# A change to a kernel

A Trainium2 kernel in raw Bass. Each change is traced through the code before it is run; then its result is given, and at the end why.

## The inputs

From the reference program:

~~~python
D_MODEL = 1024
BATCH = 1
SEQ = 256
DEPTH = 2
HEAD_DIM = 64
MIX_WIDTH = D_MODEL
GROUP_WIDTH = MIX_WIDTH // 2
N_HEADS = GROUP_WIDTH // HEAD_DIM
CONV_WIDTH = 31
MOBA_BLOCK = 256
MOBA_TOPK = 3
MOBA_Q_CHUNK = 32
NSA_KV_HEADS = 2
NSA_KV_WIDTH = NSA_KV_HEADS * HEAD_DIM
NSA_CMP_LEN = 32
NSA_CMP_STRIDE = 16
NSA_CMP_HIDDEN = 256
NSA_SEL_BLOCK = 64
NSA_TOPN = 16
NSA_WINDOW = 512
NSA_Q_CHUNK = 64
NSA_FORCE = 1e4
SWA_KV_HEADS = 2
SWA_KV_WIDTH = SWA_KV_HEADS * HEAD_DIM
SWA_WINDOW = 128
BAND_Q_BLOCK = 128
EPS = 1e-6
NEG = -1e30
TINY = 1e-30
EVEN_SIZES = (GROUP_WIDTH, GROUP_WIDTH, GROUP_WIDTH, GROUP_WIDTH, GROUP_WIDTH, GROUP_WIDTH, GROUP_WIDTH)
ODD_SIZES = (GROUP_WIDTH, NSA_KV_WIDTH, NSA_KV_WIDTH, NSA_KV_WIDTH, NSA_KV_WIDTH, NSA_KV_WIDTH,
             NSA_KV_WIDTH, 3 * N_HEADS, GROUP_WIDTH, GROUP_WIDTH, SWA_KV_WIDTH, SWA_KV_WIDTH, GROUP_WIDTH)
EVEN_IN = sum(EVEN_SIZES)
ODD_IN = sum(ODD_SIZES)
DEPTH_2 = 1
RET_HEADS = 4
RET_DK = 256
def setup_inputs(seed=0):
    out = dict(first_inputs(seed))
    for name, value in second_inputs(seed + 1).items():
        if name != "x":
            out[name + "_2"] = value
    return out
def setup_inputs(seed=0):
    import zlib
    import numpy as np
    out = dict(_drawn_inputs(seed))
    spreads = {}
    factors = {'norm_g': 4.363,
     'a_conv_b': 3.586,
     'a_ln_g': 8.0,
     'a_ln_b': 8.0,
     'b_qnorm_g': 8.0,
     'b_knorm_g': 8.0,
     'c_qnorm_g': 8.0,
     'c_knorm_cmp_g': 8.0,
     'c_knorm_slc_g': 8.0,
     'c_knorm_win_g': 8.0,
     'c_pos_k': 8.0,
     'c_pos_v': 35.793,
     'c_k_b1': 8.0,
     'c_k_b2': 37.169,
     'c_v_b1': 35.309,
     'c_v_b2': 22.521,
     'd_qnorm_g': 8.0,
     'd_knorm_g': 8.0,
     'd_sinks': 41.216,
     'norm1_g_2': 5.464,
     'ret_gn_g_2': 37.312,
     'ret_gn_b_2': 36.731,
     'norm2_g_2': 17.156,
     'norm_f_g_2': 24.008,
     'rel_bias_2': 27.355}
    for name, (base, spread) in spreads.items():
        noise = np.random.default_rng([zlib.crc32(name.encode()), seed]).standard_normal(out[name].shape)
        drawn = base * np.exp(spread * noise) if base else spread * noise
        out[name] = jnp.asarray(drawn.astype(out[name].dtype))
    for name, factor in factors.items():
        out[name] = (out[name] * factor).astype(out[name].dtype)
    return out
~~~

## The kernel

This version passes the check below. Parts that the changes do not touch are left out, as marked.

~~~python
import numpy as np
import concourse.bass as bass
from concourse import mybir
from contextlib import ExitStack
F32 = mybir.dt.float32
F32R = mybir.dt.float32r
ALU = mybir.AluOpType
ACT = mybir.ActivationFunctionType
AX = mybir.AxisListType
P = 128
S = 256
TT = S // P
D = 1024
KD = D // P
GW = 512
HD = 64
NH = 8
TAPS = 31
# ... lines 19 to 24 left out
UNIT = 2048
NRAW = 4
NHI = 3
NPP = 3
PADW = S + TAPS - 1
# ... lines 30 to 32 left out
HROW = 32
ARENA = 18568
EV = dict(uv=0, ug=512, za=1024, bq=1536, bk=2048, bv=2560, zb=3072)
OD = dict(qc=0, zc=1304, qd=1816, zd=2584)
OD_ONE = dict(kcvc=((512, 256),), kskw=((768, P), (1024, P)), vsvw=((896, P), (1152, P)), vdgt=((2456, P), (1280, 24)),
              kd=((2328, P),))
IN2 = dict(rq=0, rk=1024, rv=2048, rg=4096, ga=10752, gb=11776)
IN2_ATT = 6144
PAIRED = ("qc0", "qc1", "qd0", "qd1", "zc0", "zc1", "zd0", "zd1")
RET_FILL = [x for g in range(AG) for x in ([f"aq{g}_{i}" for i in range(2)], [f"ak{g}_{i}" for i in range(2)])] + \
# ... lines 43 to 50 stand in the diff
BRANCHES = ["wr0"] + [f"wa{i}" for i in range(4)] + [f"wr{i}" for i in range(1, 4)]
def fills_of(fill):
    return list(dict.fromkeys(x.split(".")[0] for items in fill for x in items if x != "/" and x[1] != ":"))
def late(items):
    return [x for x in items if x[:2] == "L:"]
def prompt(items):
    return [x[2:] for x in items if x[:2] == "E:"]
def around(items):
    at = items.index("/") if "/" in items else len(items)
    return items[:at], items[at + 1:]
def group_plan():
    own = lambda names: [(n, [n]) for n in names]
    parts_of = lambda n: [f"{n}a", f"{n}b"] if n[:2] == "ad" else [] if n == "modA" else [n]
    out = own(["uv0", "ug0", "uv1", "ug1"]) + [(f"dl{g}", []) for g in range(AG)]
# ... lines 65 to 73 left out
    rows = lambda n: [(n, [f"{n}a"]), (f"{n}:0", [f"{n}b"]), (f"{n}:1", [f"{n}b"])]
# ... lines 75 to 84 left out
PLAN = group_plan()
GROUPS = [g for g, _ in PLAN]
GROUP_AT = {n: i for i, n in enumerate(GROUPS)}
UNITS_OF = dict(PLAN)
WEIGHTS = list(dict.fromkeys(u for _, us in PLAN for u in us))
WEIGHT_AT = {n: i for i, n in enumerate(WEIGHTS)}
# ... lines 91 to 97 stand in the diff
        b = min(range(2 if g in TWO else NPP), key=lambda x: last.get(x, -1))
        bank[g], uses[g] = b, count.get(b, 0)
        last[b], count[b] = n, uses[g] + 1
    return bank, uses
BANK_OF, USES = take_banks()
def last_in(b, group):
    return [g for g in BANKED[:FILL_AT[group]] if BANK_OF[g] == b][-1]
SPLIT = [u for u in WEIGHTS[WEIGHT_AT["rq0"]:] if u[:2] != "ad"]
SPLIT_AT = {n: i for i, n in enumerate(SPLIT)}
# ... lines 107 to 112 left out
def take_slots(units, slots_of):
    at, before, last = [], [], {}
    for n, u in enumerate(units):
        at.append(min(slots_of(n, u), key=lambda x: last.get(x, -1)))
# ... lines 117 to 120 left out
EARLY = [NRAW + 2 + i for i in range(3)]
ALONE = {u: NRAW + 5 + i for i, u in enumerate(("ad9a", "ad9b", "ad10a", "ad10b", "ad11a", "ad11b"))}
def raw_slots_of(n, u):
    if u in ALONE:
        return [ALONE[u]]
    if u in SPLIT_AT:
        return range(NRAW + sum(n >= WEIGHT_AT[start] for start in RAW_MORE))
    return EARLY if n >= WEIGHT_AT["wo1_0"] else [*range(NRAW), *EARLY]
# ... lines 129 to 135 stand in the diff
            LOADS.remove(_u)
        LOADS.insert(LOADS.index(_before), _u)
def loads_after():
    out, most = {}, -1
    for u in LOADS:
        before = RAW_BEFORE[WEIGHT_AT[u]]
        if before is not None:
            most = max(most, LAST_READ[WEIGHTS[before]])
        elif u in ALONE:
            most = max(most, GROUP_AT["wr3" if u[2] == "1" else "wo1_0"])
        elif u in RAW_MORE:
# ... lines 147 to 150 left out
def raw_target(n):
    return 16 * RAW_AT[:n + 1].count(RAW_AT[n])
# ... lines 153 to 161 left out
ONES_AT = CONV_AT + 4 * TAPS
IDENT_AT = ONES_AT + P
SINKS_AT = IDENT_AT + P
EPS_AT = SINKS_AT + NH
N_COLS = EPS_AT + 1
# ... lines 167 to 202 left out
def mixer_kernel(nc, a, out):
    ctx = ExitStack()
    with ctx:
        sems = {}
        def sem(name):
            if name not in sems:
                sems[name] = ctx.enter_context(nc.semaphore(name))
            return sems[name]
        def sb(name, shape, dt=F32):
            return ctx.enter_context(nc.sbuf_tensor(name, shape, dt))
        def over(name, under, at, shape):
            return nc.alloc_sbuf_tensor_at(name, shape, F32R, offset=nc.lookup_mloc(under).addr + 4 * at)
        def cut(ap, n):
            return ap.rearrange("p (k n) -> p k n", n=n)
# ... lines 217 to 221 left out
        xT = sb("xT", [P, KD, S])
        parts = sb("parts", [P, 2, KD, S], F32R)
        h32 = nc.alloc_sbuf_tensor_at("h32", [P, KD, S], F32, offset=nc.lookup_mloc(parts).addr)
        wide = sb("wide", [P, KD * S])
        cols = sb("cols", [P, N_COLS])
# ... lines 227 to 237 left out
        rstd = sb("rstd", [P, 512])
        q_rstd = sb("q_rstd", [P, 3, 2, 8])
        stat = sb("stat", [P, 3, 20])
        bn = sb("bn", [P, 2, 10])
        tmp = sb("tmp", [P, 2, 512])
        arena = sb("arena", [P, ARENA])
        ones, ident, sinks, eps = (cols[:, at:at + n] for at, n in ((ONES_AT, P), (IDENT_AT, P), (SINKS_AT, NH), (EPS_AT, 1)))
        at = np.cumsum([0] + list(SMALL.values())).tolist()
        halves, kw2, vw2, vb2, rel = (small[:, at[i]:at[i + 1]] for i in range(len(SMALL)))
        kw2, vw2, vb2, rel = cut(kw2, 2 * HD), cut(vw2, HD), vb2[0:NCMP], rel[0:32]
        def place(at, *shape):
# ... lines 249 to 251 left out
            if len(shape) == 2:
                return cut(v, shape[1])
            if len(shape) == 3:
                return v.rearrange("p (a b c) -> p a b c", b=shape[1], c=shape[2])
            return v
        alibi = place(0, NH, S)
        swa = place(2048, NH, S)
        ada_cols = place(11904, 6 * D // HROW)
        silu_c = place(11520, KD, 32)
# ... lines 261 to 272 stand in the diff
        vs, vw, vd = place(L + 2816, 2, P), place(L + 3072, 2, P), place(L + 3328, 2, P)
        gates = place(L + 3584, 2, 24)
        kcn = place(L + 3632, 2 * NCMP)
        vcn = place(L + 3664, P)
        yT1 = place(L + 4232, KD, S)
        kcv = cut(wide[:, 0:512], S)
        pairs = wide[:, 512:1536].rearrange("p (v g t) -> p v g t", v=2, g=2)
        hid_row = cut(wide[:, 1536:2048], 2 * P)
# ... lines 281 to 299 left out
        raw_slots = [raw[:, i] for i in range(NRAW)] + [probT[:, 0:UNIT], arena[:, 16384:16384 + UNIT]] + \
# ... lines 301 to 321 left out
        st = ctx.enter_context(nc.psum_tensor("sums", [P, 512], F32))
        sc = [ctx.enter_context(nc.psum_tensor(f"scores{i}", [P, 512], F32)) for i in range(2)]
# ... lines 324 to 327 left out
        raw_in = [sem(f"raw_in{i}") for i in range(NRAW + 2 + len(EARLY) + len(ALONE))]
# ... lines 329 to 331 left out
        first_in, setup_in = sem("first_in"), sem("setup_in")
        x_in = [sem("x_in0"), sem("x_in1")]
        const_in, rot_in = sem("const_in"), sem("rot_in")
        h_full, h_hi, h_ready = sem("h_full"), sem("h_hi"), sem("h_ready")
        stream_sq = sem("stream_sq")
        norm_sq, norm_sum = sem("norm_sq"), sem("norm_sum")
        norm_var, norm_sqrt, norm_done = sem("norm_var"), sem("norm_sqrt"), sem("norm_done")
        sc_ready, sc_free = sem("sc_ready"), sem("sc_free")
        mx_ready, exp_done, p_ready = sem("mx_ready"), sem("exp_done"), sem("p_ready")
# ... lines 341 to 343 left out
        def col(name, k=0, n=1):
            return cols[:, COL_AT[name][0] + k:COL_AT[name][0] + k + n]
# ... lines 346 to 350 left out
        def evacuated(name):
            return bank_free[BANK_OF[name]], USES[name] + 1
        def free_of(name):
            return bank_free[BANK_OF[name]]
        def squares_of(name, k):
            return 4 * STREAM[name] + (k if name == "xf" else k // 2) + 1
        def norms_before(name):
            return sum(n not in STREAM for n in NORMS[:NORM_AT[name]])
        def rstd_of(name):
            if name in K_NORMS:
                return rstd[:, 320 + 8 * K_NORMS.index(name):][:, 0:8]
            if name in STREAM:
                return stream_rstd
# ... lines 364 to 368 left out
        class Steps:
            def __init__(self, eng, name):
                self.eng, self.sem, self.n = eng, sem(name), 0
            def did(self, ins):
                ins.then_inc(self.sem, 1)
                self.n += 1
            def settle(self):
                self.eng.wait_ge(self.sem, self.n)
# ... lines 377 to 385 stand in the diff
                    sp.wait_ge(proj_ready, LAST_READ[WEIGHTS[before]] + 1)
                elif u[:3] == "ad9":
                    sp.wait_ge(po_free, STEPS_TO["d"])
                elif u[:3] == "ad1":
                    sp.wait_ge(proj_ready, GROUP_AT["wr3"] + 1)
                elif u == RAW_MORE[0]:
                    sp.wait_ge(po_free, STEPS_TO["a"])
                elif u == RAW_MORE[1]:
                    sp.wait_ge(proj_ready, GROUP_AT["wr3"] + 1)
                size = int(np.prod(unit_shape(u)))
                sp.dma_start(raw_slots[RAW_AT[n]][:, 0:size], a["weights"][n][:, 0:size]).then_inc(raw_in[RAW_AT[n]], 16)
                if u == "bq1":
                    sp.dma_start(alibi, a["alibi"]).then_inc(sem("alibi_in"), 16)
                if u == "ug1":
                    for dst, src in ((onehot, a["onehot"]), (linemask, a["linemask"])):
                        sp.dma_start(dst, src).then_inc(sem("line_const_in"), 16)
                if u == "bq0":
                    sp.dma_start(fold, a["fold"]).then_inc(sem("fold_in"), 16)
                if u == "bv1":
                    for dst, src in ((cmp_bias[:], a["cmp_bias"]), (swa, a["swa"])):
                        sp.dma_start(dst, src).then_inc(const_in, 16)
                if u == "wo0_0":
                    for dst, src in ((cos_t[:], a["cos"]), (sin_t[:], a["sin"])):
                        sp.dma_start(dst, src).then_inc(rot_in, 16)
                if u == "rq3":
                    sp.wait_ge(po_free, STEPS_TO["d"])
                    sp.dma_start(decay, a["decay"]).then_inc(sem("decay_in"), 16)
                    sp.dma_start(late_fold, a["fold"]).then_inc(sem("late_fold_in"), 16)
                if u == "wo0_3":
                    sp.wait_ge(sem("line_ready"), 1)
                    sp.dma_start(line_d.rearrange("g h u -> h g u"), line).then_inc(sem("line_out"), 16)
                if u == "kskw":
                    sp.wait_ge(sem("line_out"), 16)
                    sp.dma_start(lines_d, line_d.rearrange("g h u -> (g h u)").unsqueeze(0).broadcast_to([P, AG * AH * LINE])) \
                        .then_inc(sem("lines_out"), 16)
                if u == "rv0a":
                    sp.wait_ge(sem("lines_out"), 16)
                    sp.wait_ge(sem("ada_cols"), ADA_GROUPS - 2)
                    row = AG * AH * LINE
                    skew = bass.AP(lines_d.tensor, P - 1, [[row - 1, P], [LINE, AG * AH], [1, S]])
                    sp.dma_start(dil_bias[:].rearrange("p g h j -> p (g h) j"), skew).then_inc(sem("dil_in"), 16)
# ... lines 427 to 442 left out
        def _(pe):
            state = dict(filled=0, norm=0, head=0, stream=0, lo=-1)
            def begin(name):
                assert state["filled"] <= FILL_AT[name] < state["filled"] + NPP, name
                if USES[name]:
                    pe.wait_ge(bank_free[BANK_OF[name]], USES[name])
                return bank(name)
            def end(last):
                last.then_inc(proj_ready, 1)
                state["filled"] += 1
# ... lines 453 to 480 left out
            def features(name, hi, lo, chunks, wait=None):
# ... lines 482 to 490 left out
                for i, (j, k, whi, wlo, u, in_unit) in enumerate(todo):
# ... lines 492 to 495 left out
                    dst = b[:, S * j:S * j + S]
# ... lines 497 to 503 left out
            def project(name, fresh=None):
                wait = None if fresh is None else lambda k: pe.wait_ge(h_ready, KD * fresh + k + 1)
                u = UNITS_OF[name][0]
                if u not in SPLIT_AT:
                    return plain(name, h32, wait)
                features(name, *h_parts, [[(u, P * j, 0)] for j in range(2)], wait)
# ... lines 510 to 575 left out
            def column_sums(k, first, stop):
                for t in range(TT):
                    at = S * k + P * t
                    last = nc.tensor.matmul(st[:, 2 * t:2 * t + 2], wide[:, at:at + P], ones[:, 0:2], start=first and t == 0,
                                            stop=stop and t == TT - 1)
                return last
            def stream_spread(name):
# ... lines 583 to 586 left out
                last.then_inc(sem("stream_spread"), 1)
# ... lines 588 to 616 left out
            def scores(u):
# ... lines 618 to 620 left out
                elif part == "c" and br == 0:
                    pe.wait_ge(norm_done, NORM_AT["cmp"] + 1)
                elif part != "a":
                    for group in key_groups("kd" if part == "d" else "kskw"):
                        pe.wait_ge(*evacuated(group))
# ... lines 626 to 658 left out
            def mix(u):
# ... lines 660 to 668 left out
                else:
                    for bi in range(2):
# ... lines 671 to 680 left out
                        for i, (v, p) in enumerate(todo):
# ... lines 682 to 685 left out
            def token_sums(chunks, done):
                for c in range(4):
                    last = nc.tensor.matmul(st[:, 0:S], ones[:], chunks[:, c, :], start=c == 0, stop=c == 3)
                last.then_inc(sem(done), 1)
            def between(name):
                if name == "N:kd":
                    spread("sp_kd", 0, 1, "kd")
                elif name[:2] == "ad":
                    ada(name)
# ... lines 695 to 700 stand in the diff
                elif name == "L:sq":
                    pe.wait_ge(sem("ln_sq"), 1)
                    token_sums(cut(wide[:, 1024:2048], S), "ln_sum")
                elif "." in name:
                    chunk(*name.split("."))
                elif name[1] != ":":
# ... lines 707 to 717 stand in the diff
                for u in units[begun:2]:
                    scores(u)
                for i, u in enumerate(units):
                    if i + 2 < len(units):
                        scores(units[i + 2])
                    before, after = around(fill[i])
# ... lines 724 to 746 left out
            def ada(name, silu=silu_c, middle=None):
                b = begin(name)
                for i, u in enumerate(UNITS_OF[name]):
# ... lines 750 to 752 left out
                    pe.wait_ge(raw_in[RAW_AT[n]], raw_target(n))
                    w = cut(raw_slots[RAW_AT[n]], 512)
                    for k in range(4):
                        last = nc.tensor.matmul(b[32 * k:32 * k + 32, :], silu[:, 4 * i + k, :], w[:, k, :],
                                                start=i == 0, stop=i == 1)
                end(last)
# ... lines 759 to 774 stand in the diff
            for g in range(AG):
                b = begin(f"dl{g}")
                end(nc.tensor.matmul(b[0:AH, 0:LINE], rel[:, AH * g:AH * g + AH], onehot[:, g, :], start=True, stop=True))
            project("bq0")
            project("bq1")
            head_sums("bq0")
            project("bk0")
            head_sums("bq1")
            project("bk1")
# ... lines 784 to 792 left out
            pe.wait_ge(*evacuated("bv1"))
            pe.wait_ge(*evacuated(last_in(2, "zb0")))
# ... lines 795 to 804 left out
            def y_of(layer):
                made = [(sem("y_a_ready"), 1), (sem("y_a_ready"), 2), (po_free, 2), (po_free, 4)] if layer == 0 else \
                    [(po_free, STEPS_TO["b"] + 2 * i + 2) for i in range(4)]
                return lambda k: pe.wait_ge(*made[k // 2]) if k % 2 == 0 else None
# ... lines 809 to 823 left out
            def hidden_rows(v, name, group):
                b = begin(group)
                for nb in range(2):
                    n = WEIGHT_AT[f"{name}{nb}"]
                    pe.wait_ge(raw_in[RAW_AT[n]], raw_target(n))
# ... lines 829 to 834 left out
            def hidden_columns(v, name, group):
                pe.wait_ge(*evacuated(group))
# ... lines 837 to 846 left out
            pe.wait_ge(*evacuated("hTk"))
# ... lines 848 to 857 left out
            pe.wait_ge(*evacuated("hTv"))
# ... lines 859 to 863 left out
            end(last)
            scores(PART["c"][0])
            chunk("zc0", "0")
            head_sums("kd")
            scores(PART["c"][1])
            chunk("zc0", "1")
            pe.wait_ge(*evacuated("vsvw"))
            pe.wait_ge(*evacuated("vdgt"))
            pe.wait_ge(*evacuated("vc2"))
# ... lines 873 to 881 stand in the diff
                    plain(f"wo1_{i}", yT1)
            output(1, "x2", product, ("ad8", "ad9"))
            project_two(("rq0", "rq1"), 2)
            pe.wait_ge(sem("ada_cols"), ADA_GROUPS - 2)
            mod_columns("modB", fold, ada_cols, ADA_ONE, ADA_TWO)
            for name in [f"rq{i}" for i in range(2, 4)] + [f"rk{i}" for i in range(4)]:
                project(name)
# ... lines 889 to 896 left out
            for h in range(RH):
                pe.wait_ge(*evacuated(f"rk{h}"))
# ... lines 899 to 908 left out
                pe.wait_ge(*evacuated(f"rv{h}:0"))
                pe.wait_ge(*evacuated(f"rv{h}:1"))
# ... lines 911 to 928 left out
            for n in "qk":
                for i in range(2):
                    pe.wait_ge(*evacuated(f"a{n}2_{i}"))
            scores(PART["a"][0])
            token_rows("av2", lambda: scores(PART["a"][1]))
            for t in range(TT):
                pe.wait_ge(*evacuated(f"av2:{t}"))
# ... lines 936 to 944 left out
            def merged_product(i):
                if i == 0:
                    ready = lambda k: pe.wait_ge(y_ready, 8 + k // 2 + 1)
# ... lines 948 to 969 left out
        def _(act):
# ... lines 971 to 988 left out
            def ready(name, ahead=True):
                if ahead:
                    passing(name)
                act.wait_ge(proj_ready, GROUP_AT[name] + 1)
                return bank(name)
            def copy_out(name, dst, fn=ACT.Copy, scale=1.0):
                b = ready(name)
                nc.scalar.activation(dst, b[:], fn, scale=scale).then_inc(free_of(name), 1)
# ... lines 997 to 1049 left out
            def transposed_out(u, rounds):
                part, step, br, last_br, at, qt, n = UNITS[u]
                m = 3 if part == "a" else 4
                for r in rounds:
# ... lines 1054 to 1060 left out
                    nc.scalar.activation(pT(u, br, r)[0:w, 0:m, :], cut(transposed(u, r)[0:w, 0:P * m], P), ACT.Copy).then_inc(pt_ready, 1)
            two = lambda t, i: fl(t[:, 2 * i:2 * i + 2])
            hi_of = lambda i: fl(parts[:, 0, 2 * i:2 * i + 2])
            def between(name):
                if name[0] == "z":
                    i = int(name[2])
                    dst = tmp[:, i] if name[1] == "a" else \
                        fl((yT0 if name[1] == "b" else yT1)[:, (0 if name[1] == "c" else 4) + 2 * i:][:, 0:2])
                    nc.scalar.activation(dst, ready(name)[:], ACT.Tanh, scale=0.5).then_inc(sem("z_tanh"), 1)
                elif name == "L:centre":
                    act.wait_ge(sem("ln_centred"), 1)
                    nc.scalar.activation(wide[:, 1024:2048], fl(yT0[:, 0:4]), ACT.Square).then_inc(sem("ln_sq"), 1)
                elif name == "L:var":
                    act.wait_ge(sem("ln_var"), 1)
                    nc.scalar.activation(rstd[:, 0:S], rstd[:, 0:S], ACT.Sqrt).then_inc(sem("ln_sqrt"), 1)
                elif name == "L:scale":
                    between("za1")
                    act.wait_ge(sem("ln_scaled"), 1)
                    for c in range(4):
                        nc.scalar.activation(wide[:, 1024 + S * c:1024 + S * c + S], yT0[:, c, :], ACT.Silu, bias=col("a_ln_b", c),
                                             scale=col("a_ln_g", c)).then_inc(sem("ln_silu"), 1)
# ... lines 1082 to 1108 left out
            def narrow_attention(units, fill):
                exps(units[0])
                for i, u in enumerate(units):
# ... lines 1112 to 1117 left out
                        exps(units[i + 1])
                    transposed_out(u, range(key_tiles(u)))
                    for name in late(fill[i]):
                        between(name)
            def operand_high(pieces):
                for i, (dst, src, wait) in enumerate(pieces):
# ... lines 1124 to 1130 stand in the diff
                stream_squares(2 * i, 2 * i + 2, (x_in[i // 2], 16))
            act.dma_start(small[:], a["small"]).then_inc(setup_in, 16)
# ... lines 1133 to 1142 stand in the diff
            root("bq0")
            head_squares("bk0", fl(bkT[:, 0:2]))
            root("bq1")
            head_squares("bk1", fl(bkT[:, 2:4]))
            root("bk0")
            root("bk1")
# ... lines 1149 to 1151 left out
            narrow_attention(PART["b"], FILL_B)
# ... lines 1153 to 1160 left out
            act.wait_ge(*evacuated("kcvc"))
# ... lines 1162 to 1167 left out
            nc.scalar.activation(vs, values[:, :, 0:P], ACT.Copy).then_inc(sem("vs_ready"), 1)
            nc.scalar.activation(vw, values[:, :, P:2 * P], ACT.Copy).then_inc(free_of("vsvw"), 1)
# ... lines 1170 to 1174 left out
            nc.scalar.activation(vd, b[:, :, 0:P], ACT.Copy).then_inc(sem("vd_ready"), 1)
            root("qc1")
            nc.scalar.activation(gates, b[:, :, P:P + 24], ACT.Sigmoid).then_inc(free_of("vdgt"), 1)
            def hidden_silu(v, group, bias):
# ... lines 1179 to 1181 left out
                last.then_inc(free_of(group), 1)
            def hidden_copy(v, group):
                b = ready(group, v == 0)
                nc.scalar.activation(hid_row[:, v, :], b[:, 0:2 * P], ACT.Copy).then_inc(free_of(group), 1)
# ... lines 1186 to 1190 left out
            nc.scalar.activation(kcn, b[:, 0:30], ACT.Identity, bias=col("c_k_b2")).then_inc(free_of("kc2"), 1)
            act.wait_ge(*evacuated("kc2"))
            act.wait_ge(norm_sum, NORM_AT["cmp"])
# ... lines 1194 to 1223 left out
            for h in range(RH):
# ... lines 1225 to 1230 left out
                for half in range(2):
# ... lines 1232 to 1236 left out
                    last.then_inc(free_of(f"rt{h}_{half}"), 1)
# ... lines 1238 to 1250 left out
            def gained(k):
                nc.scalar.activation(h32[:, k, :], xT[:, k, :], ACT.Copy, scale=col("norm_f_g_2", k)).then_inc(sem("x_gained"), 1)
            for i in range(16):
# ... lines 1254 to 1256 left out
                act.wait_ge(*evacuated(f"f1_{i}"))
                nc.scalar.activation(two(hid_hi, i), tmp[:, i % 2], ACT.Square).then_inc(sem("hid_high"), 1)
# ... lines 1259 to 1265 left out
            for i in range(4):
                act.wait_ge(h_full, KD * 2 + i + 1)
                act.dma_start(out[:, 512 * i:512 * i + 512], wide[:, 512 * i:512 * i + 512]).then_inc(sem("stored"), 16)
            act.wait_ge(sem("stored"), 64)
        @block.vector
        def _(dve):
            own = Steps(dve, "dve_step")
            V = nc.vector
            def ready(name):
                dve.wait_ge(proj_ready, GROUP_AT[name] + 1)
                return bank(name)
            def variance(name):
                n = NORM_AT[name]
                w = NORM_W.get(name, 512)
                dve.wait_ge(norm_sum, n + 1)
                if name in K_NORMS:
                    V.tensor_scalar(rstd_of(name), st[:, 0:8], 1.0 / HD, EPS, ALU.mult, ALU.add).then_inc(norm_var, 1)
                    return
                if n:
                    dve.wait_ge(norm_done, n)
                if name in Q_NORMS:
                    V.tensor_scalar(rstd_of(name), st[:, 0:8], HD * EPS, None, ALU.add).then_inc(norm_var, 1)
                    return
                V.tensor_scalar(rstd[:, 0:w], st[:, 0:w], 1.0 / HD, EPS, ALU.mult, ALU.add).then_inc(norm_var, 1)
            def inverse(name, w):
                dve.wait_ge(norm_sqrt, NORM_AT[name] + 1)
                own.did(V.reciprocal(rstd[:, 0:w], rstd[:, 0:w]))
                own.settle()
            def stream_norm(name, gain, shift=None):
                n = STREAM[name]
                split = shift is not None
                def low(k):
                    dve.wait_ge(h_hi, KD * (n - 2) + k + 1)
                    h, hi = wide[:, S * k:S * k + S], parts[:, 0, k, :].bitcast(F32)
                    V.scalar_tensor_tensor(parts[:, 1, k, :], h, mod[:, shift + k:shift + k + 1], hi, ALU.add, ALU.subtract) \
                        .then_inc(h_ready, 1)
                dve.wait_ge(norm_sqrt, NORM_AT[name] + 1)
                V.reciprocal(stream_rstd, stream_rstd).then_inc(norm_var, 1)
                dve.wait_ge(sem("stream_spread"), n + 1)
                spread = st[:, S:2 * S]
                if name == "xf":
                    for i in range(4):
                        dve.wait_ge(sem("x_gained"), 2 * i + 2)
                        V.tensor_tensor(cut(wide[:, 512 * i:512 * i + 512], S), h32[:, 2 * i:2 * i + 2],
# ... lines 1310 to 1316 stand in the diff
                        low(k)
                V.tensor_copy(bn[:, 0, 9:10], stream_rstd[:, 0:1]).then_inc(norm_done, 1)
            def head_norm_end(name, src, dst, gain):
                if name in COLUMNS:
                    dve.wait_ge(norm_sqrt, NORM_AT[name] + 1)
                    if name in Q_NORMS:
                        dve.wait_ge(*evacuated(src))
                    V.reciprocal(rstd_of(name), rstd_of(name)).then_inc(norm_done, 1)
# ... lines 1325 to 1327 left out
                dve.wait_ge(*evacuated(src))
                V.scalar_tensor_tensor(dst, dst, col(gain), rstd[:, 0:w], ALU.mult, ALU.mult).then_inc(norm_done, 1)
            def keys_out(group, src, dst, gain):
                dve.wait_ge(*evacuated(src))
                b = ready(group)
                V.scalar_tensor_tensor(dst, b[:, 0:dst.shape[-1]], col(gain), dst, ALU.mult, ALU.mult).then_inc(free_of(group), 1)
            def score_max(u):
# ... lines 1335 to 1339 left out
                if part != "a":
                    dve.wait_ge(norm_done, NORM_AT[f"{'bq' if part == 'b' else 'q' + part}{at}"] + 1)
                if part == "a":
                    for g in range(AG):
                        ins = V.tensor_tensor_reduce(out=e[:, g, 0:n], in0=sc[g // 2][:, S * (g % 2):S * (g % 2) + n],
                                                     in1=dil_bias[:, g, at, S - n:S], scale=1.0, scalar=-3e38,
                                                     op0=ALU.add, op1=ALU.max, accum_out=s[:, g:g + 1])
                    ins.then_inc(sc_free, 1)
                    dve.wait_ge(sc_free, u + 1)
                    V.tensor_reduce(s[:, 4:5], s[:, 0:3], AX.X, ALU.max, negate=True).then_inc(mx_ready, 1)
                    return
                for i in range(4):
# ... lines 1352 to 1355 left out
                    ins = V.scalar_tensor_tensor(e[:, i, 0:n], sc[f][:, S * bi:S * bi + n],
                                                 q_rstd[:, "bcd".index(part), at, i8:i8 + 1], bias, ALU.mult, ALU.add)
                    if i < 3:
                        own.did(ins)
                    else:
                        ins.then_inc(sc_free, 1)
                own.settle()
                dve.wait_ge(sc_free, u + 1)
# ... lines 1364 to 1381 stand in the diff
                m = 1 if part == "a" else 4
                dve.wait_ge(exp_done, u + 1)
                if part == "d":
                    own.did(V.tensor_tensor(s[:, 8:12], s[:, 8:12], s[:, 12:16], ALU.add))
                    own.settle()
                if part == "c" and br == 0:
                    own.did(V.tensor_scalar(s[:, 8:8 + m], s[:, 8:8 + m], 1e-30, None, ALU.max))
                    own.settle()
                own.did(V.reciprocal(s[:, 8:8 + m], s[:, 8:8 + m]))
                own.settle()
                if part == "a":
                    V.tensor_scalar(e[:, 0:AG, 0:n], e[:, 0:AG, 0:n], s[:, 8:9], None, ALU.mult).then_inc(p_ready, 1)
# ... lines 1394 to 1400 left out
            def mixed_out(u):
# ... lines 1402 to 1411 left out
                dve.wait_ge(*evacuated(gate))
                y = y[:, c + 2 * at:c + 2 * at + 2, P * qt:P * qt + P]
                V.scalar_tensor_tensor(y, cut(po[:, 0:S], P), 0.5, y, ALU.mult, ALU.mult).then_inc(po_free, 1)
            def gate_out(name):
# ... lines 1416 to 1421 left out
                V.scalar_tensor_tensor(t, t, 1.0, bank(name)[:], ALU.add, ALU.mult).then_inc(free_of(name), 1)
            def ada_out(name, flip=ada_flip, table=ada_cols, first=0):
                g = int(name[2:]) - first
                V.transpose(flip, ready(name)[:]).then_inc(free_of(name), 1)
                dve.wait_ge(*evacuated(name))
                V.tensor_copy(table[:, 16 * g:16 * g + 16], cut(flip, HROW)[:, :, 0]).then_inc(sem("ada_cols"), 1)
                state["cols"] = state.get("cols", 0) + 1
                dve.wait_ge(sem("ada_cols"), state["cols"])
            def mod_out(name, lo, hi):
                b = cut(ready(name)[:, 0:4 * (hi - lo)], 4)
                for c in range(4):
                    rows = slice(HROW * c, HROW * c + HROW)
                    ins = V.tensor_tensor(mod[rows, lo:hi], b[rows, :, c], col("b_ada_2", lo, hi - lo)[rows], ALU.add)
                    if c < 3:
                        own.did(ins)
                ins.then_inc(free_of(name), 1)
                own.settle()
                dve.wait_ge(*evacuated(name))
            def between(name):
# ... lines 1441 to 1449 left out
                elif name == "L:centre":
# ... lines 1451 to 1453 left out
                    V.tensor_tensor(y_a, y_a, every(rstd[:, 0:S]), ALU.subtract).then_inc(sem("ln_centred"), 1)
                elif name == "L:var":
                    dve.wait_ge(sem("ln_sum"), 1)
                    dve.wait_ge(sem("ln_centred"), 1)
                    V.tensor_scalar(rstd[:, 0:S], st[:, 0:S], 1.0 / GW, EPS, ALU.mult, ALU.add).then_inc(sem("ln_var"), 1)
                elif name == "L:scale":
# ... lines 1460 to 1462 left out
                    V.tensor_tensor(y_a, y_a, every(rstd[:, 0:S]), ALU.mult).then_inc(sem("ln_scaled"), 1)
                elif name[:2] == "rg":
                    i = int(name[2])
                    y = fl(yretT[:, 2 * i:2 * i + 2])
                    dve.wait_ge(*evacuated(f"rt{i // 2}_{i % 2}"))
                    dve.wait_ge(*evacuated(name))
                    V.tensor_tensor(y, y, tmp[:, i % 2], ALU.mult).then_inc(sem("rg_done"), 1)
# ... lines 1470 to 1505 left out
            def operand_low(pieces):
                for dst, src, hi in pieces:
                    state["y"] += 1
                    dve.wait_ge(y_hi, state["y"])
                    V.tensor_tensor(dst, src, hi.bitcast(F32), ALU.subtract).then_inc(y_ready, 1)
# ... lines 1511 to 1525 stand in the diff
            def taps(i, lo, hi):
                for tap in range(lo, hi):
                    for c in (2 * i, 2 * i + 1):
                        y, h = yT0[:, c, :], hpad[:, c, tap:tap + S]
                        if tap == 0:
                            own.did(V.tensor_scalar(y, h, conv_col(c, 0), col("a_conv_b", c), ALU.mult, ALU.add))
                        else:
                            dve.wait_ge(own.sem, own.n - 1)
                            own.did(V.scalar_tensor_tensor(y, h, conv_col(c, tap), y, ALU.mult, ALU.add))
# ... lines 1535 to 1537 left out
            for g in range(AG):
                b = ready(f"dl{g}")
                V.tensor_tensor(line[:, g, :], b[0:AH, 0:LINE], linemask[:, g, :], ALU.add).then_inc(free_of(f"dl{g}"), 1)
            for g in range(AG):
                dve.wait_ge(*evacuated(f"dl{g}"))
            V.tensor_copy(bn[0:AH, 1, 9:10], line[:, 0, 0:1]).then_inc(sem("line_ready"), 1)
# ... lines 1544 to 1564 left out
            V.tensor_copy(bn[:, 1, 9:10], yT0[:, 0, 0:1]).then_inc(sem("conv_done"), 1)
            score_max(PART["b"][1])
            def conv_end():
                for c in range(2):
# ... lines 1569 to 1571 left out
                    dve.wait_ge(*evacuated(f"za{c}"))
# ... lines 1573 to 1576 left out
            def fold_squares(name, i):
                if i < 3:
                    dve.wait_ge(stream_sq, squares_of(name, 2 * i + 1))
                    a, b = (wide[:, S * k:S * k + S] for k in (2 * i, 2 * i + 1))
                    V.tensor_tensor(a, a, b, ALU.add).then_inc(sem("sq_folded"), 1)
            def residual(layer):
                for i in range(4):
                    b = ready(f"wo{layer}_{i}")
                    x = fl(xT[:, 2 * i:2 * i + 2])
                    V.tensor_tensor(x, b[:], x, ALU.add).then_inc(free_of(f"wo{layer}_{i}"), 1)
# ... lines 1587 to 1597 left out
            for v, pos in enumerate(("c_pos_k", "c_pos_v")):
                for g in range(2):
                    src = pairs[:, v, g, :]
# ... lines 1601 to 1668 left out
            for name in BRANCHES:
# ... lines 1670 to 1673 left out
                gate, dst = (gaT, mT) if name[1] == "r" else (gbT, gbT)
# ... lines 1675 to 1681 left out
            def gated_residual(names, per, gate):
                for i, name in enumerate(names):
                    b = ready(name)
                    for j in range(per):
                        k = per * i + j
                        ins = V.scalar_tensor_tensor(xT[:, k, :], b[:, S * j:S * j + S], mod[:, gate + k:gate + k + 1], xT[:, k, :],
# ... lines 1688 to 1738 left out
def lay_out(inputs):
    v = {n: np.asarray(inputs[n]) for n in inputs}
    tiles = lambda w: w.reshape(-1, P, w.shape[-1]).transpose(1, 0, 2).reshape(P, -1)
    def unit(u):
# ... lines 1743 to 1770 left out
        if u[:2] == "wo":
            src, c = (v["w_out"][0] if u[2] == "0" else v["w_o_2"][0]), 0
        elif u[:2] == "f1":
            src, c, i = v["w_ff1_2"][0], 0, int(u[3:])
        elif u[:2] in EV:
            src, c = v["e_w_in"][0], EV[u[:2]]
        elif u[:2] in IN2:
            src, c = v["w_in_2"][0], IN2[u[:2]]
        else:
            src, c = v["w_in_2"][0], IN2_ATT + 1536 * int(u[2]) + 512 * "qkv".index(u[1])
        return tiles(src[:, c + 256 * i:c + 256 * i + 256])
    weights = np.zeros((len(WEIGHTS), P, UNIT), np.float32)
    for n, u in enumerate(WEIGHTS):
        part = unit(u)
# ... lines 1785 to 1793 left out
    small = [(p[:, None] // HD == p[None, :] // HD).astype(np.float32), kw2, tiles(v["c_v_w2"][0]),
             np.broadcast_to(np.tile(v["c_v_b2"].reshape(HD), 2), (P, 2 * HD)), rel]
# ... lines 1796 to 1809 left out
~~~

## The check

Each version is built for the chip and then run in the instruction-level simulator with its race detector on. The run must end, and the outputs must be finite and agree with the reference within bounds. A version can fail by a data race, a semaphore race, a deadlock, NaN or inf, wrong values, a read of memory that it has not written, or a refusal by the build. The simulator fills memory that was never written with NaN and refuses most reads of bytes that still belong to an earlier tile.

## Change 1, to the kernel above

~~~diff
--- before.py
+++ after.py
@@ -43,8 +43,8 @@
     [[f"av{g}"] for g in range(AG)]
 FILL_B = [x.split() for x in ("zb1 ad0 L:mean E:zb0", "za0 L:sq E:zb1 E:ad0 L:centre", "za1 E:za0 L:var", "ad1 L:scale")]
 FILL_CD = [x.split() for x in (
-    "N:kd E:zc0", "zc1.0 E:kd", "zc1.1", "ad4 E:zc1", "zd0.0 E:ad4", "zd0.1", "ad5 E:zd0", "zd1.0 E:ad5", "zd1.1", "ad6 E:zd1",
-    "E:ad6", "modA", "ad7 E:modA", "E:ad7", "", "")]
+    "N:kd E:zc0", "zc1.0 E:kd", "zc1.1", "E:zc1", "ad4", "zd0.0 E:ad4", "modA", "zd0.1 E:modA", "zd1.0 E:zd0", "ad5", "zd1.1 E:ad5",
+    "ad6 E:zd1", "ad7 E:ad6", "H:wo1_0 E:ad7", "H:wo1_1", "")]
 HEAD_B, HEAD_CD = ["bv1", "sp_bk1", "zb0"], ["vc2", "zc0", "sp_kd"]
 GATED = [f"rg{i}" for i in range(8)] + [f"ga{i}" for i in range(4)] + [f"gb{i}" for i in range(4)]
 FILL_A = [[GATED[2 * i], "/", GATED[2 * i + 1]] for i in range(8)]
@@ -91,7 +91,7 @@
 LAST_READ = {u: max(i for i, (_, us) in enumerate(PLAN) if u in us) for u in WEIGHTS}
 BANKED = [g for g in GROUPS if f"{g}:1" not in GROUP_AT]
 FILL_AT = {n: i for i, n in enumerate(BANKED)}
-TWO = {"zb0", "zc0", "sp_kd", *fills_of(FILL_B), *fills_of(FILL_CD)}
+TWO = {"zb0", "zc0", "sp_kd", "wo1_0", "wo1_1", *fills_of(FILL_B), *fills_of(FILL_CD)}
 def take_banks():
     bank, uses, last, count = {}, {}, {}, {}
     for n, g in enumerate(BANKED):
@@ -129,7 +129,7 @@
 RAW_AT, RAW_BEFORE = take_slots(WEIGHTS, raw_slots_of)
 HI_AT, HI_BEFORE = take_slots(SPLIT, lambda n, u: range(NHI + sum(n >= SPLIT_AT[start] for start in HI_MORE)))
 LOADS = [u for u in WEIGHTS if u not in ("ad8a", "ad8b", "ad9a", "ad9b", "ad10a", "ad10b", "ad11a", "ad11b")]
-for _us, _before in ((("rq0", "rq1"), "wo1_0"), (("rq2",), "wo1_3"), (("ad8a", "ad8b", "ad9a", "ad9b"), "rq3"),
+for _us, _before in ((("rq0", "rq1"), "wo1_2"), (("rq2",), "wo1_3"), (("ad8a", "ad8b", "ad9a", "ad9b"), "rq3"),
                      (("ad10a", "ad10b", "ad11a", "ad11b"), "f1_2")):
     for _u in _us:
         if _u in LOADS:
@@ -261,12 +261,13 @@
         fold = place(11776, P)
         late_fold, late_cols, late_flip = sq[:, 0:P], rstd[:, S:S + HROW], wide[:, 0:512]
         late_silu = cut(sq[:, P:P + S], HROW)
-        stream_rstd = rstd[:, 352:356]
+        stream_rstd, no_sinks = rstd[:, 352:356], rstd[:, 360:368]
         line = arena[0:AH, 10240:10240 + AG * LINE].rearrange("p (g u) -> p g u", g=AG)
         L = 12288
         bqT, bkT, bv = place(L, 4, S), place(L + 1024, 4, S), place(L + 2048, 2, GW)
         hpad = place(L + 3072, 4, PADW)
         yT0 = place(L + 4232, KD, S)
+        x_scaled = yT0
         u_val = cut(wide[:, 0:1024], S)
         qcT, qdT = place(L, 4, S), place(L + 1024, 4, S)
         ksT, kwT, kdT = place(L + 2048, S), place(L + 2304, S), place(L + 2560, S)
@@ -377,9 +378,11 @@
         block = ctx.enter_context(nc.Block())
         @block.sync
         def _(sp):
-            for i in range(2):
+            for i, half_in in enumerate((sem("uv0_half"), raw_in[RAW_AT[0]])):
+                at = slice(UNIT // 2 * i, UNIT // 2 * (i + 1))
                 sp.dma_start(xT[:, 4 * i:4 * i + 4], cut(a["x"], S)[:, 4 * i:4 * i + 4]).then_inc(x_in[i], 16)
-            for u in LOADS:
+                sp.dma_start(raw_slots[RAW_AT[0]][:, at], a["weights"][0][:, at]).then_inc(half_in, 16)
+            for u in LOADS[1:]:
                 n = WEIGHT_AT[u]
                 before = RAW_BEFORE[n]
                 if before is not None:
@@ -695,6 +698,8 @@
                 elif name == "modA":
                     pe.wait_ge(sem("ada_cols"), ADA_ONE // 4)
                     mod_columns(name, fold, ada_cols, 0, ADA_ONE)
+                elif name[:2] == "H:":
+                    output_half(name[2:], 0, yT1, y_of(1))
                 elif name == "L:mean":
                     pe.wait_ge(sem("conv_done"), 1)
                     token_sums(yT0[:, 0:4], "ln_mean")
@@ -707,11 +712,11 @@
                     project(name)
             def output_half(name, half, y, piece):
                 plain(name, y, piece, range(KD // 2 * half, KD // 2 * (half + 1)), fresh=half == 0, done=half == 1)
-            def chunk(name, j):
+            def chunk(name, j, src=h32):
                 b, c = begin(name) if j == "0" else bank(name), P * int(j)
                 w = whole(name)
                 for k in range(KD):
-                    last = nc.tensor.matmul(b[:, 2 * c:2 * c + S], w[:, k, c:c + P], h32[:, k, :], start=k == 0, stop=k == KD - 1)
+                    last = nc.tensor.matmul(b[:, 2 * c:2 * c + S], w[:, k, c:c + P], src[:, k, :], start=k == 0, stop=k == KD - 1)
                 if c + P == unit_shape(name)[1]:
                     end(last)
             def attention(units, fill, begun=0):
@@ -759,16 +764,28 @@
             def mod_columns(name, folding, table, lo, hi):
                 b = begin(name)
                 end(nc.tensor.matmul(b[:, 0:4 * (hi - lo)], folding, table[:, 4 * lo:4 * hi], start=True, stop=True))
+            def first_unit(name):
+                b = begin(name)
+                w = cut(raw_slots[RAW_AT[0]], 256)
+                pe.wait_ge(sem("uv0_half"), 16)
+                for k in range(KD):
+                    pe.wait_ge(sem("x_scaled"), k + 1)
+                    if k == KD // 2:
+                        pe.wait_ge(raw_in[RAW_AT[0]], raw_target(0))
+                    for j in range(2):
+                        last = nc.tensor.matmul(b[:, S * j:S * j + S], w[:, k, P * j:P * j + P], x_scaled[:, k, :],
+                                                start=(k, j) == (0, 0), stop=(k, j) == (KD - 1, 1))
+                end(last)
+            first_unit("uv0")
             pe.wait_ge(first_in, 16)
-            for k in range(KD):
-                pe.wait_ge(stream_sq, squares_of("x0", k))
-                last = column_sums(k, k == 0, k == KD - 1)
-            last.then_inc(norm_sum, 1)
+            pe.wait_ge(sem("x0_folded"), 1)
+            column_sums(0, True, True).then_inc(norm_sum, 1)
             state["norm"] += 1
+            chunk("ug0", "0", x_scaled)
             stream_spread("x0")
-            project("uv0", fresh=0)
-            for name in ("ug0", "uv1", "ug1"):
-                project(name)
+            chunk("ug0", "1", x_scaled)
+            project("uv1", fresh=0)
+            project("ug1")
             pe.wait_ge(setup_in, 16)
             pe.wait_ge(sem("line_const_in"), 32)
             pe.wait_ge(sem("silu_c_ready"), 1)
@@ -873,9 +890,6 @@
             pe.wait_ge(*evacuated(last_in(2, "zc0")))
             narrow_attention(PART["c"] + PART["d"], FILL_CD)
             def product(i):
-                if i == 0:
-                    for j in range(2):
-                        output_half(f"wo1_{j}", 0, yT1, y_of(1))
                 if i < 2:
                     output_half(f"wo1_{i}", 1, yT1, y_of(1))
                 else:
@@ -1124,7 +1138,8 @@
                     for w in wait:
                         act.wait_ge(*w)
                     nc.scalar.activation(dst, src, ACT.Copy).then_inc(y_hi, 1)
-            act.dma_start(cols[:], a["vectors"]).then_inc(first_in, 16)
+            act.dma_start(cols[:, 0:16], a["vectors"][:, 0:16]).then_inc(sem("norm_g_in"), 16)
+            act.dma_start(cols[:, 16:], a["vectors"][:, 16:]).then_inc(first_in, 16)
             act.wait_ge(first_in, 16)
             table(ACT.Sqrt)
             for i in range(4):
@@ -1133,10 +1148,13 @@
             root("x0")
             act.wait_ge(sem("silu_c_zero"), 1)
             nc.scalar.activation(silu_c[:, :, 0], col("c_2", 0, 8), ACT.Silu).then_inc(sem("silu_c_ready"), 1)
+            act.wait_ge(sem("stream_spread"), 1)
+            nc.scalar.activation(rstd[:, 0:S], st[:, S:2 * S], ACT.Copy).then_inc(sem("x0_rows"), 1)
             table(ACT.Sigmoid)
-            for i in range(2):
-                copy_out(f"uv{i}", wide[:, 512 * i:512 * i + 512])
-                copy_out(f"ug{i}", tmp[:, i], fn=ACT.Sigmoid)
+            act.wait_ge(*evacuated("ug0"))
+            nc.scalar.activation(tmp[:, 0], tmp[:, 0], ACT.Sigmoid).then_inc(sem("ug0_gate"), 1)
+            copy_out("uv1", wide[:, 512:1024])
+            copy_out("ug1", tmp[:, 1], fn=ACT.Sigmoid)
             table(ACT.Sqrt)
             head_squares("bq0", fl(bqT[:, 0:2]))
             head_squares("bq1", fl(bqT[:, 2:4]))
@@ -1310,7 +1328,7 @@
                                         spread.unsqueeze(1).broadcast_to([P, 2, S]), ALU.mult).then_inc(h_full, 1)
                     return
                 for k in range(KD):
-                    dst, made = (h32[:, k, :], h_ready) if n < 2 else (wide[:, S * k:S * k + S], h_full)
+                    dst, made = (h32[:, k, :], h_ready) if n == 1 else (wide[:, S * k:S * k + S], h_full)
                     V.scalar_tensor_tensor(dst, xT[:, k, :], gain[:, k:k + 1], spread, ALU.mult, ALU.mult).then_inc(made, 1)
                 if split:
                     for k in range(KD):
@@ -1364,18 +1382,15 @@
                 if part == "b" or part == "c" and br:
                     V.tensor_reduce(s[:, 4:8], e[:, :, 0:n], AX.X, ALU.max, negate=True).then_inc(mx_ready, 1)
                     return
-                own.did(V.tensor_reduce(s[:, 0:4], e[:, :, 0:n], AX.X, ALU.max))
+                own.did(V.tensor_reduce(s[:, 0:4], e[:, :, 0:n], AX.X, ALU.max, negate=True))
                 own.settle()
-                sk = sinks[:].rearrange("p (f b) -> p f b", f=2)[:, :, 2 * at:2 * at + 2]
-                if part == "d":
-                    own.did(V.tensor_tensor(cut(s[:, 0:4], 2), cut(s[:, 0:4], 2), sk, ALU.max))
-                    own.settle()
-                ins = V.tensor_scalar(s[:, 4:8], s[:, 0:4], -1e28, -1.0, ALU.max, ALU.mult)
-                if part == "d":
-                    own.did(ins)
-                    own.settle()
-                    ins = V.tensor_tensor(cut(s[:, 12:16], 2), cut(s[:, 4:8], 2), sk, ALU.add)
-                ins.then_inc(mx_ready, 1)
+                if part == "c":
+                    V.tensor_scalar(s[:, 4:8], s[:, 0:4], 1e28, None, ALU.min).then_inc(mx_ready, 1)
+                    return
+                sk, down = (cut(v[:], 4)[:, :, 2 * at:2 * at + 2] for v in (sinks, no_sinks))
+                own.did(V.tensor_tensor(cut(s[:, 4:8], 2), cut(s[:, 0:4], 2), down, ALU.min))
+                own.settle()
+                V.tensor_tensor(cut(s[:, 12:16], 2), cut(s[:, 4:8], 2), sk, ALU.add).then_inc(mx_ready, 1)
             def normalise(u):
                 part, step, br, last_br, at, qt, n = UNITS[u]
                 e, s = prob(u), stat[:, u % 3]
@@ -1511,15 +1526,32 @@
             def parts_low(src, pieces=range(4)):
                 operand_low([(two(parts[:, 1], i), two(src, i), two(parts[:, 0], i)) for i in pieces])
             V.memset(silu_c[:], 0.0).then_inc(sem("silu_c_zero"), 1)
+            own.did(V.memset(hpad[:, :, 0:TAPS - 1], 0.0))
+            dve.wait_ge(sem("norm_g_in"), 16)
+            for k in range(KD):
+                dve.wait_ge(x_in[k // 4], 16)
+                V.tensor_scalar(x_scaled[:, k, :], xT[:, k, :], col("norm_g", k), None, ALU.mult).then_inc(sem("x_scaled"), 1)
             dve.wait_ge(first_in, 16)
-            for i in range(2):
-                dve.wait_ge(x_in[i], 16)
-            stream_norm("x0", col("norm_g", 0, 8))
-            own.did(V.memset(hpad[:, :, 0:TAPS - 1], 0.0))
-            own.settle()
+            own.did(V.tensor_scalar(no_sinks, sinks, -1.0, None, ALU.mult))
+            dve.wait_ge(stream_sq, 4)
+            for n in (1024, 512):
+                own.did(V.tensor_tensor(wide[:, 0:n], wide[:, 0:n], wide[:, n:2 * n], ALU.add))
+                own.settle()
+            V.tensor_tensor(wide[:, 0:S], wide[:, 0:S], wide[:, S:2 * S], ALU.add).then_inc(sem("x0_folded"), 1)
+            dve.wait_ge(norm_sqrt, 1)
+            V.reciprocal(stream_rstd, stream_rstd).then_inc(norm_var, 1)
+            dve.wait_ge(sem("stream_spread"), 1)
+            dve.wait_ge(sem("x_scaled"), KD)
+            for k in range(KD):
+                V.tensor_tensor(h32[:, k, :], x_scaled[:, k, :], st[:, S:2 * S], ALU.mult).then_inc(h_ready, 1)
+            V.tensor_copy(bn[:, 0, 9:10], stream_rstd[:, 0:1]).then_inc(norm_done, 1)
+            dve.wait_ge(sem("x0_rows"), 1)
+            rows = rstd[:, 0:S].unsqueeze(1).broadcast_to([P, 2, S])
+            for name, dst in (("uv0", u_val[:, 0:2]), ("ug0", cut(tmp[:, 0], S))):
+                V.tensor_tensor(dst, cut(ready(name)[:], S), rows, ALU.mult).then_inc(free_of(name), 1)
             def padded(i):
                 dve.wait_ge(*evacuated(f"uv{i}"))
-                dve.wait_ge(*evacuated(f"ug{i}"))
+                dve.wait_ge(*((sem("ug0_gate"), 1) if i == 0 else evacuated("ug1")))
                 V.tensor_tensor(hpad[:, 2 * i:2 * i + 2, TAPS - 1:], cut(tmp[:, i], S), u_val[:, 2 * i:2 * i + 2], ALU.mult) \
                     .then_inc(sem("hpad_ready"), 1)
                 dve.wait_ge(sem("hpad_ready"), i + 1)
~~~

### Trace

1. The hunks in order.
- FILL_CD is rescheduled (16 entries before and after). `modA` and `ad5` now fall between the two chunks of `zd0` and `zd1`, and `H:wo1_0`, `H:wo1_1` are new.
- TWO gains wo1_0 and wo1_1, so they use banks 0 and 1.
- LOADS puts rq0, rq1 before wo1_2.
- New views: `no_sinks` = rstd 360:368 and `x_scaled` = yT0.
- SP splits weight 0 into two DMAs (`uv0_half`, raw_in).
- PE gets the `H:` branch, `chunk(..., src)`, `first_unit`, the folded x0 sum and a chunked ug0. `product` loses the early halves.
- ACT splits the `cols` DMA, copies the spread to rstd 0:256 (`x0_rows`) and gates ug0 in place.
- DVE: `n == 1` in stream_norm, new max code for c and d, x_scaled, the folds, h32, and the uv0/ug0 evacuation.

2. Weight 0. `uv0` has 2048 columns per partition, cut into 8 rows of 256. Columns 0:1024 hold k=0..3 and signal `uv0_half`; 1024:2048 hold k=4..7 and signal raw_in at 16. `first_unit` waits for the half at the start and for `raw_target(0)`=16 at k=4. LOADS[1:] drops only uv0. This closes.

3. `first_unit` accumulation. Only (0,0) starts. The (0,1) matmul writes columns 256:512, whose bits that start cleared, so it overwrites. This agrees with the bank-wide clear in the Trainium skill's PSUM page. ug0's second chunk starts again and clears bits, but the data of chunk 0 is complete and stays.

4. `x_scaled`: arena 12288+4232=16520 to 18568, exactly ARENA; hpad ends at 12288+4216. Later conv taps write yT0 only after `padded`, which follows the evacuation of uv0 and ug0, so PE's reads are over. Other early views in the omitted lines cannot be checked. `norm_g` must lie in columns 0:16; COL_AT is left out.

5. Folds. DVE waits `stream_sq` 4, adds 1024, then 512, then 256 columns, settling between. PE's `column_sums(0, True, True)` waits `x0_folded`. The sum over eight k is kept. u_val's write to wide follows norm_sqrt, hence norm_sum, hence the PE read. This closes.

6. The spread in `st[:, S:2 * S]`. ACT does `act.wait_ge(sem("stream_spread"), 1)` and reads it into rstd. DVE does `dve.wait_ge(sem("stream_spread"), 1)` and reads the same columns in eight `tensor_tensor`s. Neither waits on the other until `x0_rows`, after DVE's eight reads. The Trainium skill's PSUM page counts ScalarE-read with VectorE-read on one bank and quadrant as a collision. Whether the check reports a read against a read is not shown, so this stays a possible bank conflict.

7. Banks uv0, ug0, uv1 are the first uses of three banks; ug1 reuses uv0's after DVE's release. DVE needs `x0_rows`, ACT needs only the spread, and PE issues the spread before ug0's second chunk. No cycle. `ug0_gate` orders the in-place sigmoid before `padded(0)`.

8. Softmax maxima. For c: min(-max, 1e28) equals the old value. For d: min(-max, -sink), then plus sink, equals the old values for finite sinks. `no_sinks` is written after first_in and settled by the folds. Whether a 512-wide norm overwrites columns 360:368 depends on NORM_W, left out.

9. `modA` in slot 6 waits `ADA_ONE // 4`. ad4 is released in slot 5. ADA_ONE is left out; at 16 columns of shift and scale four groups suffice. No finding.

10. Bank use in the new fill. fills_of keeps first appearances: zc1, ad4, zd0, modA, zd1, ad5, ad6, ad7. With two banks, zd1 reuses zd0's bank, released by `E:zd0` in the same slot 8. Same-slot release also appears in FILL_B, where ad0 takes zb0's bank beside `E:zb0`. ad5 takes modA's (released slot 7), ad6 takes zd1's (slot 11), wo1_0 takes ad6's (slot 12), wo1_1 takes ad7's (slot 13). The `begin` assertion holds: at modA, filled = FILL_AT[zd0], one below.

11. Does `proj_ready` still name the group that ended? `end` only adds 1. PE's order is zd0.0 (slot 5), modA begin and end (slot 6), zd0.1 and zd0's end (slot 7). Let G = GROUP_AT[zd0]. With the plan in fills_of order, modA is G+1. modA's end therefore raises `proj_ready` to G+1, the value that means "zd0 is done". The same happens with ad5's end, which reaches GROUP_AT[zd1]+1 in slot 9 before zd1.1 in slot 10. The PLAN line for FILL_CD is left out, but `parts_of` gives modA an empty list beside the ad units, which fits that list being passed through it.

12. Who trusts G+1? ACT's tanh of zd0 does, in slot 8; its exact order against PE slot 7 depends on omitted lines. SP does too: `sp.wait_ge(proj_ready, LAST_READ[WEIGHTS[before]] + 1)`. Which load has zd0 as `before`? Before wo1_0 the choice is least recently used over `[*range(NRAW), *EARLY]`, seven slots, hence each unit replaces the one seven earlier. From zd0 at n: zd1 n+1, ad5a n+2, ad5b n+3, ad6a n+4, ad6b n+5, ad7a n+6, ad7b n+7. ad7b lands in zd0's slot.

13. Is something else holding ad7b back? SP issues in LOADS order. ad7a replaces ad4b, and its wait is met at ad4's end, before zd0 begins. No printed wait on ad7b but `proj_ready` >= G+1 applies; the special names for a wait before the load in the SP loop are `ad9`, `ad1…` and RAW_MORE. `u[:3] == "ad1"` does not match ad7b. After modA's end in slot 6, the DMA may write all 2048 columns of that slot. In slot 7 `chunk("zd0", "1")` still reads `w[:, k, 128:256]` for k=0..7 from it. Its raw_in wait was already met in slot 5 and does not order it before or after the new DMA. In the old schedule zd0.0 and zd0.1 had no group ending between them, so G+1 really meant zd0.

14. Remaining places. `H:` is skipped by `prompt` and `late`, and on PE it reaches `output_half` with yT1 chunks 0..3, waiting po_free for the c steps. rq0, rq1 now stand behind wo1_0 and wo1_1 in the SP queue.

15. Weighing. The strongest fault is the raw slot of zd0: ad7b's DMA write and PE's second-chunk read have no order between them, because modA's end spends the count meant for zd0. It rests on the plan following fills_of, which the printed code strongly suggests. The simultaneous ACT and DVE reads of `st` come earlier in time but may not be reported. Both are unordered accesses, so the forecast is a data race.

Verdict before the run: it fails with a data race (chance of passing: 23 in 100).

### Result

The version failed with a data race.

~~~text
PsumBankConflict: PSUM bank conflict (core 0): DVE READ(sums) and the earlier Activation READ(sums) both use PSUM bank 3, partitions 0-31, and nothing orders them: the earlier instruction is Activation instruction #11 and engine DVE is only synchronized with Activation instructions through #9.
Prior Instruction I-7335 : ACT Activation wait:S[stream_spread]>=1 out=[dt.float32@rstd_set:[[512, 128], [1, 256]]] in=[dt.float32@sums_set+256:[[512, 128], [1, 256]], 0, 1, 0] func=ActivationFunctionType.Copy  update:S[x0_rows]++1
Current Instruction I-8377 : DVE TensorTensor wait:S[x_scaled]>=8 out=[dt.float32@h32_50_set:[[2048, 128], [1, 256]]] in=[dt.float32@arena_set+16520:[[18568, 128], [1, 256]], dt.float32@sums_set+256:[[512, 128], [1, 256]]] op=AluOpType.mult  update:S[h_ready]++1
~~~

## Trying a fix

Step 6 found it: Activation's `x0_rows` copy and DVE's `h_ready` multiply both read `sums`, bank 3, unordered; DVE should wait for `x0_rows` first. Steps 11 to 13 expose likely reuse of zd0's raw slot, so `modA` and `ad5` must follow the split gates' last chunks.

~~~diff
--- before.py
+++ after.py
@@ -44,6 +44,6 @@
 FILL_B = [x.split() for x in ("zb1 ad0 L:mean E:zb0", "za0 L:sq E:zb1 E:ad0 L:centre", "za1 E:za0 L:var", "ad1 L:scale")]
 FILL_CD = [x.split() for x in (
-    "N:kd E:zc0", "zc1.0 E:kd", "zc1.1", "E:zc1", "ad4", "zd0.0 E:ad4", "modA", "zd0.1 E:modA", "zd1.0 E:zd0", "ad5", "zd1.1 E:ad5",
-    "ad6 E:zd1", "ad7 E:ad6", "H:wo1_0 E:ad7", "H:wo1_1", "")]
+    "N:kd E:zc0", "zc1.0 E:kd", "zc1.1", "E:zc1", "ad4", "zd0.0 E:ad4", "zd0.1", "modA E:zd0", "zd1.0 E:modA", "zd1.1", "ad5 E:zd1",
+    "ad6 E:ad5", "ad7 E:ad6", "H:wo1_0 E:ad7", "H:wo1_1", "")]
 HEAD_B, HEAD_CD = ["bv1", "sp_bk1", "zb0"], ["vc2", "zc0", "sp_kd"]
 GATED = [f"rg{i}" for i in range(8)] + [f"ga{i}" for i in range(4)] + [f"gb{i}" for i in range(4)]
@@ -1542,9 +1542,9 @@
             V.reciprocal(stream_rstd, stream_rstd).then_inc(norm_var, 1)
             dve.wait_ge(sem("stream_spread"), 1)
+            dve.wait_ge(sem("x0_rows"), 1)
             dve.wait_ge(sem("x_scaled"), KD)
             for k in range(KD):
                 V.tensor_tensor(h32[:, k, :], x_scaled[:, k, :], st[:, S:2 * S], ALU.mult).then_inc(h_ready, 1)
             V.tensor_copy(bn[:, 0, 9:10], stream_rstd[:, 0:1]).then_inc(norm_done, 1)
-            dve.wait_ge(sem("x0_rows"), 1)
             rows = rstd[:, 0:S].unsqueeze(1).broadcast_to([P, 2, S])
             for name, dst in (("uv0", u_val[:, 0:2]), ("ug0", cut(tmp[:, 0], S))):
~~~

The `x0_rows` increment follows the Activation read, so DVE's reads of bank 3 come after it; Activation needs nothing from those DVE reads, so no cycle forms. In `FILL_CD` the first-appearance order and 16 entries stay, each split gate ends before the next group, and every two-bank reuse has its release in an earlier slot. Left-out column offsets, early arena views and bank checks could still hide a second fault. Chance of passing: 72 in 100.

The patched version passed the check.

The run confirms that the `x0_rows` wait removes the report; the patched version was not run on a chip. It cures that fault and gives up the overlap of ACT's copy with DVE's multiplies. The `FILL_CD` half guesses at left-out plan and slot lines, and no run tested it alone. Its "must follow" is too strong: it is enough that no other group ends between a gate's two chunks.

## Why change 1 failed

The deciding rule is in the Trainium skill's PSUM page: ScalarE and VectorE on one bank and quadrant at the same time collide, reads against reads included. Two waits on the writer's one increment order each reader after PE, not the readers between themselves. In the passing kernel only DVE read the x0 spread; ACT had no such copy.

A chip is exposed too: the page measured `PSUM_COLLISION`, status 1004, and mostly wrong data for colliding readers. How far these two streams overlap in time is not run.

The trace in hindsight. The forecast was right, and step 6 found the reported pair, but step 15 ranked another pair first. Step 6's "Whether the check reports a read against a read is not shown" is settled: it does.

Step 12's choice of ad7b rests on the left-out slot and plan lines, and step 11 says the plan is unseen. That raw-slot race was not shown by any run. The patched version moves `modA` and `ad5` out from between the chunks, so its pass neither proves nor refutes the suspicion.

Steps 4, 8 and 9 leave COL_AT, NORM_W and ADA_ONE to omitted lines. The patched version keeps the code of steps 4 and 8, and the check accepts it.

To carry over. When a change adds a second engine's access, a read included, to a PSUM bank and quadrant, check for an order between it and every other engine's access there, whichever columns they touch. Two readers that each wait on the writer's one increment have no order between themselves.
